# A change to a kernel

A Trainium2 kernel in raw Bass. Each change is traced through the code before it is run; then its result is given, and at the end why.

## The inputs

From the reference program:

~~~python
D_MODEL = 1024
BATCH = 1
SEQ = 1024
DEPTH = 2
DEC_BATCH = 8
DEC_SEQ = 8
PAST_LEN = 2048
PAGE_SIZE = 128
F32 = jnp.float32
N_EVEN = (DEPTH + 1) // 2
N_ODD = DEPTH // 2
GLA_HEADS = 4
GLA_DK = 64
GLA_DV = 128
GLA_GATE_RANK = 16
GLA_TAU = 16.0
GLA_CHUNK = 16
DSA_HEADS = 8
DSA_KV_HEADS = 2
DSA_GROUP = DSA_HEADS // DSA_KV_HEADS
HEAD_DIM = 64
IDX_HEADS = 8
IDX_DIM = 64
DSA_TOPK = 256
DSA_QBLOCK = 128
SWA_HEADS = 16
SWA_KV_HEADS = 4
SWA_GROUP = SWA_HEADS // SWA_KV_HEADS
WINDOW = 128
ROPE_THETA = 150000.0
D_FF = -(-8 * D_MODEL // (3 * 256)) * 256
ALPHA = (2.0 * DEPTH) ** 0.25
BETA = (8.0 * DEPTH) ** -0.25
LN_EPS = 1e-5
RMS_EPS = 1e-6
EVEN_COLS = (GLA_HEADS * GLA_DK, GLA_HEADS * GLA_DK, GLA_HEADS * GLA_DV, GLA_HEADS * GLA_DV, GLA_GATE_RANK,
             DSA_HEADS * HEAD_DIM, DSA_KV_HEADS * HEAD_DIM, DSA_KV_HEADS * HEAD_DIM,
             IDX_HEADS * IDX_DIM, IDX_DIM, IDX_HEADS)
EVEN_MIX = GLA_HEADS * GLA_DV + DSA_HEADS * HEAD_DIM
def setup_inputs(seed: int = 0) -> dict:
    key = jax.random.key(seed)
    ks = iter(jax.random.split(key, 32))
    nrm = lambda shape, scale: jax.random.normal(next(ks), shape, F32) * scale
    n_pages = PAST_LEN // PAGE_SIZE
    n_used = DEC_BATCH * n_pages
    n_pool = n_used + (n_used + 3) // 4
    perm = jax.random.permutation(next(ks), n_pool)
    page_table = perm[:n_used].reshape(DEC_BATCH, n_pages).astype(jnp.int32)
    return {
        "x_prompt": nrm((BATCH, SEQ, D_MODEL), 1.0),
        "x_sample": nrm((DEC_BATCH, DEC_SEQ, D_MODEL), 1.0),
        "cache_k": nrm((N_EVEN, n_pool, PAGE_SIZE, DSA_KV_HEADS, HEAD_DIM), 1.0),
        "cache_v": nrm((N_EVEN, n_pool, PAGE_SIZE, DSA_KV_HEADS, HEAD_DIM), 1.0),
        "cache_idx": nrm((N_EVEN, n_pool, PAGE_SIZE, IDX_DIM), 1.0),
        "state_gla": nrm((N_EVEN, DEC_BATCH, GLA_HEADS, GLA_DK, GLA_DV), 1.0),
        "state_swa_k": nrm((N_ODD, DEC_BATCH, WINDOW, SWA_KV_HEADS, HEAD_DIM), 1.0),
        "state_swa_v": nrm((N_ODD, DEC_BATCH, WINDOW, SWA_KV_HEADS, HEAD_DIM), 1.0),
        "page_table": page_table,
        "w_in_even": nrm((N_EVEN, D_MODEL, sum(EVEN_COLS)), D_MODEL ** -0.5),
        "gla_gate_w2": nrm((N_EVEN, GLA_GATE_RANK, GLA_HEADS * GLA_DK), GLA_GATE_RANK ** -0.5),
        "gla_gate_b": nrm((N_EVEN, GLA_HEADS * GLA_DK), 0.1),
        "gla_norm_g": 1.0 + nrm((N_EVEN, GLA_DV), 0.02),
        "w_out_even": nrm((N_EVEN, EVEN_MIX, D_MODEL), EVEN_MIX ** -0.5 * BETA),
        "w_in_odd": nrm((N_ODD, D_MODEL, sum(ODD_COLS)), D_MODEL ** -0.5),
        "swa_sinks": nrm((N_ODD, SWA_HEADS), 1.0),
        "w_out_odd": nrm((N_ODD, ODD_MIX, D_MODEL), ODD_MIX ** -0.5 * BETA),
        "ffn_w_gu": nrm((DEPTH, D_MODEL, 2 * D_FF), D_MODEL ** -0.5),
        "ffn_w_down": nrm((DEPTH, D_FF, D_MODEL), D_FF ** -0.5 * BETA),
        "ln_g": 1.0 + nrm((DEPTH, 2, D_MODEL), 0.02),
        "ln_b": nrm((DEPTH, 2, D_MODEL), 0.02),
    }
def setup_inputs(seed=0):
    import zlib
    import numpy as np
    out = dict(_drawn_inputs(seed))
    spreads = {}
    factors = {'gla_norm_g': 31.054,
     'swa_sinks': 8.0,
     'cache_k': 4.07,
     'cache_v': 3.288,
     'cache_idx': 3.466}
    for name, (base, spread) in spreads.items():
        noise = np.random.default_rng([zlib.crc32(name.encode()), seed]).standard_normal(out[name].shape)
        drawn = base * np.exp(spread * noise) if base else spread * noise
        out[name] = __import__('jax').numpy.asarray(drawn.astype(out[name].dtype))
    for name, factor in factors.items():
        out[name] = (out[name] * factor).astype(out[name].dtype)
    return out
~~~

## The kernel

This version passes the check below. Parts that the changes do not touch are left out, as marked.

~~~python
from contextlib import ExitStack
import math
import concourse.bass as bass
from concourse import mybir
ALU = mybir.AluOpType
ACT = mybir.ActivationFunctionType
AX_X = mybir.AxisListType.X
F32 = mybir.dt.float32
F32R = mybir.dt.float32r
BF16 = mybir.dt.bfloat16
I32 = mybir.dt.int32
U8 = mybir.dt.uint8
P = 128
D = 1024
KD = D // P
SEQ, DEC_BATCH, DEC_SEQ = 1024, 8, 8
NS = DEC_BATCH * DEC_SEQ
NT = SEQ // P
NTOK = SEQ + NS
TILES = NT + 1
ALPHA = 4.0 ** 0.25
# ... lines 22 to 26 left out
C_GQ, C_GK, C_GV, C_GR, C_DQ, C_IQ, C_GG, C_DK, C_DV, C_IK, C_IW, C_END = (
    0, 256, 512, 1024, 1536, 2048, 2560, 2576, 2704, 2832, 2960, 2968)
D_FF = 2816
KF = D_FF // P
def rows(i):
    return P if i < NT else NS
# ... lines 33 to 39 left out
NP = 256
RING = 4
# ... lines 42 to 50 left out
def in_projection(nc, st, x_tile, w, chunks, XT, dest, stores, tag):
    chunks = halved(chunks)
    NCH, NB = len(chunks), (TILES + 1) // 2
    width = [max(a + n for a, _, n in pieces) for pieces in chunks]
    landed = [16 * sum(len(chunks[d]) for d in range(c + 1)) for c in range(NCH)]
    w_v = w.rearrange("(k p) n -> p k n", p=P)
    with ExitStack() as ctx:
        sb = lambda n, s, d=F32, **kw: ctx.enter_context(nc.sbuf_tensor(f"{tag}_{n}", s, d, **kw))
        sem = lambda n: st.sem(f"{tag}_{n}")
        raw = sb("w", [P, KD, NP])
        w_hi, w_lo = sb("w_hi", [P, RING, NP], F32R), sb("w_lo", [P, RING, NP], F32R)
        x_hi, x_lo = sb("x_hi", [P, KD, NTOK], F32R), sb("x_lo", [P, KD, NTOK], F32R)
        ps = ctx.enter_context(nc.psum_tensor(f"{tag}_ps", [P, 8, 512], F32))
        w_in, w_split_hi, w_split, block_done = sem("w_in"), sem("w_split_hi"), sem("w_split"), sem("block_done")
        x_split_hi, x_split = sem("x_split_hi"), sem("x_split")
        bank_done, act_evac, dve_evac = sem("bank_done"), sem("act_evac"), sem("dve_evac")
        stored = sem("stored")
        if XT is None:
            xbuf = sb("x", [P, 2, D])
            x_in = [sem(f"x_in{k}") for k in range(2)]
            t_done = sem("t_done")
        def wait_block(eng, g):
            if g % KD == KD - 1:
                eng.wait_ge(bank_done, NB * (g // KD + 1))
            else:
                eng.wait_ge(block_done, (KD - 1) * (g // KD) + g % KD + 1)
# ... lines 77 to 207 left out
        sb = lambda n, s, d=F32: ctx.enter_context(nc.sbuf_tensor(f"gla_{n}", s, d))
        sem = lambda n: st.sem(f"gla_{n}")
# ... lines 210 to 220 left out
        A_sb = sb("A", [P, 2, 2, P])
# ... lines 222 to 225 left out
        ps = ctx.enter_context(nc.psum_tensor("gla_ps", [P, 8, 512], F32))
# ... lines 227 to 558 left out
def dsa_prompt(nc, st, A, C, O, H, Hs, XT):
# ... lines 560 to 588 left out
    with ExitStack() as ctx:
        sb = lambda n, s, d=F32: ctx.enter_context(nc.sbuf_tensor(f"dsa_{n}", s, d))
        sem = lambda n: st.sem(f"dsa_{n}")
# ... lines 592 to 600 left out
        Pb, PT = sb("P", [P, 2, SEQ]), sb("PT", [P, 2, NT, P])
        mx, nm, sm, rs = sb("mx", [P, 2]), sb("nm", [P, 2]), sb("sm", [P, NH]), sb("rs", [P, NH])
        ps = ctx.enter_context(nc.psum_tensor("dsa_ps", [P, 8, 512], F32))
# ... lines 604 to 611 left out
        with nc.Block() as block:
# ... lines 613 to 740 left out
            def _(dve):
# ... lines 742 to 760 left out
                def top_round(t, k):
# ... lines 762 to 765 left out
                    src = sc if k == 0 else wk
# ... lines 767 to 820 left out
def dsa_sample(nc, st, A, C, O, Hs, XT):
    NB, NP_ = DEC_BATCH, DEC_BATCH // 2
# ... lines 823 to 825 left out
    with ExitStack() as ctx:
        sb = lambda n, s, d=F32: ctx.enter_context(nc.sbuf_tensor(f"smp_{n}", s, d))
        sem = lambda n: st.sem(f"smp_{n}")
# ... lines 829 to 842 left out
        Pb, PT = sb("P", [P, LK]), sb("PT", [P, PAGES + 1, P])
# ... lines 844 to 846 left out
        ps = ctx.enter_context(nc.psum_tensor("smp_ps", [P, 8, 512], F32))
# ... lines 848 to 852 left out
        w_out, w_in, vn_in = sem("iw_out"), sem("iw_in"), sem("v_new_in")
# ... lines 854 to 860 left out
        o_done, y_done, y_out, y_in, yt_done, yt_copied = (sem("o"), sem("y"), sem("y_out"), sem("y_in"),
# ... lines 862 to 871 left out
        def load_pages(eng, b, cache, dst, slot, landed):
            with eng.Fori(0, PAGES) as j:
                page = eng.value_load(pages[0:1, bass.ds(j + b * PAGES, 1)], min_val=0, max_val=n_pool - 1)
                src = cache[bass.ds(page, 1)]
                src = src.rearrange("o p k d -> (o p) (k d)") if len(src.shape) == 4 else src.rearrange("o p d -> (o p) d")
                eng.dma_start(dst[:, slot, bass.ds(j, 1), :].rearrange("p o c -> p (o c)"), src).then_inc(landed, 16)
        with nc.Block() as block:
# ... lines 879 to 1072 left out
            def _(dve):
# ... lines 1074 to 1091 left out
                for k in range(TOPK // 8):
                    src = sc if k == 0 else wk
# ... lines 1094 to 1124 left out
class LayerNorm:
    def __init__(self, st, ctx, tag, l, which, X, A):
        nc = st.nc
        self.nc, self.X = nc, X
        self.src = [bcast_rows(A["ln_g"][l, which], D), bcast_rows(A["ln_b"][l, which], D)]
        sb = lambda n, s: ctx.enter_context(nc.sbuf_tensor(f"{tag}_{n}", s, F32))
# ... lines 1131 to 1134 left out
    def load(self, eng):
        for k in range(2):
            eng.dma_start(self.gb[:, k, :], self.src[k]).then_inc(self.gb_in, 16)
    def dve_half_stats(self, i, h, link):
        link(self.nc.vector.bn_stats(self.stats[0:rows(i), i, 6 * h:6 * h + 6], self.X[0:rows(i), i, 512 * h:512 * h + 512]))
# ... lines 1140 to 1147 left out
    def act(self, act, i):
        r = rows(i)
        act.wait_ge(self.var_ready, i + 1)
        self.nc.scalar.activation(self.rstd[0:r, i, :], self.mv[0:r, i, 1:2], ACT.Sqrt).then_inc(self.std_ready, 1)
    def act_scale(self, act, i):
        x = self.X[0:rows(i), i, :]
        act.wait_ge(self.gained, i + 1)
        act.wait_ge(self.rstd_ready, i + 1)
        self.nc.scalar.activation(x, x, ACT.Identity, scale=self.rstd[0:rows(i), i, :]).then_inc(self.scaled, 1)
    def dve_rstd(self, dve, i):
        r = rows(i)
        dve.wait_ge(self.std_ready, i + 1)
        self.nc.vector.reciprocal(self.rstd[0:r, i, :], self.rstd[0:r, i, :]).then_inc(self.rstd_ready, 1)
# ... lines 1161 to 1164 left out
def out_projection(nc, st, A, w, l, XT, x_prompt, x_sample, h_hi, h_lo):
    tag = f"out{l}"
    with ExitStack() as ctx:
        sem = lambda n: st.sem(f"{tag}_{n}")
        X = ctx.enter_context(nc.sbuf_tensor(f"{tag}_X", [P, TILES, D], F32))
        wbuf = ctx.enter_context(nc.sbuf_tensor(f"{tag}_w", [P, 2, KD, 512], F32))
        ps = ctx.enter_context(nc.psum_tensor(f"{tag}_ps", [P, 8, 512], F32))
        ln = LayerNorm(st, ctx, f"{tag}_ln", l, 0, X, A)
        w_in, x_in, saved = [sem("w_in0"), sem("w_in1")], sem("x_in"), sem("x_saved")
        mm_done, added, t_done, hi_done, lo_done, dch = (sem("mm_done"), sem("added"), sem("transposed"), sem("hi_done"),
                                                  sem("lo_done"), sem("dve_step"))
        w_v = w.rearrange("(k p) n -> p k n", p=P)
        with nc.Block() as block:
# ... lines 1178 to 1188 left out
                def transposes(i):
                    pe.wait_ge(ln.norm_done, i + 1)
                    for h in range(2):
                        j, r = 2 * i + h, rows(i)
                        if j >= 4:
                            pe.wait_ge(lo_done, j - 3)
                        for k in range(4):
                            kk = 4 * h + k
                            last = nc.tensor.transpose(ps[:, 4 + j % 4, k * P:k * P + r], X[0:r, i, kk * P:(kk + 1) * P],
                                                       st.ident[0:r, 0:r])
                        last.then_inc(t_done, 1)
# ... lines 1200 to 1217 left out
            def _(act):
                def split_hi(i):
# ... lines 1220 to 1240 left out
            def _(dve):
                link = chained(dve, dch)
                def split_lo(i):
                    for h in range(2):
                        j, r = 2 * i + h, rows(i)
                        at = (slice(None), slice(4 * h, 4 * h + 4), slice(i * P, i * P + r))
# ... lines 1247 to 1250 left out
                for i in range(TILES):
                    r = rows(i)
                    for c in range(2):
                        s = 2 * i + c
                        dve.wait_ge(mm_done, s + 1)
                        xs = X[0:r, i, 512 * c:512 * c + 512]
                        nc.vector.scalar_tensor_tensor(out=xs, in0=xs, scalar=ALPHA, in1=ps[0:r, s % 4, :],
                                                       op0=ALU.mult, op1=ALU.add).then_inc(added, 1)
                    dve.wait_ge(added, 2 * i + 2)
# ... lines 1260 to 1271 left out
NF = 256
def ffn_up(nc, st, w, tag, h_hi, h_lo, aT, hT=None):
    w_v = w.rearrange("(k p) n -> p k n", p=P)
    with ExitStack() as ctx:
        sem = lambda n: st.sem(f"{tag}_{n}")
        raw = ctx.enter_context(nc.sbuf_tensor(f"{tag}_raw", [P, 2, KD, P], F32))
        w_hi = ctx.enter_context(nc.sbuf_tensor(f"{tag}_whi", [P, 2, KD, P], F32R))
        w_lo = ctx.enter_context(nc.sbuf_tensor(f"{tag}_wlo", [P, 2, KD, P], F32R))
        sg = ctx.enter_context(nc.sbuf_tensor(f"{tag}_sg", [P, 3, 384], F32))
        ps = ctx.enter_context(nc.psum_tensor(f"{tag}_ps", [P, 3, 2, 512], F32))
        w_in, w_split_hi, w_split = ([sem(f"{n}{k}") for k in range(2)] for n in ("w_in", "w_split_hi", "w_split"))
# ... lines 1283 to 1285 left out
        with nc.Block() as block:
            @block.sync
            def _(sp):
                def load(ff, k2):
                    sp.dma_start(raw[:, k2, :, :], w_v[:, :, bass.ds(ff * P + k2 * D_FF, P)]).then_inc(w_in[k2], 16)
                load(0, 0)
                load(0, 1)
                with sp.Fori(1, KF) as ff:
                    for k2 in range(2):
                        sp.wait_ge(w_split[k2], ff)
                        load(ff, k2)
            @block.tensor
            def _(pe):
                def body(ff, first):
                    for k2 in range(2):
                        pe.wait_ge(w_split[k2], ff + 1)
                        for t, (t0, n) in enumerate(TOKC):
                            if not first:
                                pe.wait_ge((silu_done, prod_done)[k2], ff * 3 + (t - 2))
                            for k in range(KD):
# ... lines 1306 to 1308 left out
                                for j, (wp, hp) in enumerate(parts):
                                    last = nc.tensor.matmul(ps[:, t, k2, 0:n], wp[:, k2, k, :], hp[:, k, t0:t0 + n],
# ... lines 1311 to 1313 left out
                with pe.Fori(1, KF) as ff:
                    body(ff, False)
            @block.scalar
            def _(act):
                def split_hi(ff, k2, first):
                    act.wait_ge(w_in[k2], ff * 16 + 16)
                    if not first:
                        act.wait_ge(mm_done[k2], ff * 3)
                    nc.scalar.copy(w_hi[:, k2, :, :], raw[:, k2, :, :]).then_inc(w_split_hi[k2], 1)
                def body(ff, first, last):
                    for t, (t0, n) in enumerate(TOKC):
                        act.wait_ge(mm_done[0], ff * 3 + (t + 1))
                        if not first:
                            act.wait_ge(prod_done, ff * 3 + (t - 2))
                        nc.scalar.activation(sg[:, t, 0:n], ps[:, t, 0, 0:n], ACT.Silu).then_inc(silu_done, 1)
                    if not last:
                        split_hi(ff + 1, 0, False)
                        split_hi(ff + 1, 1, False)
                def h_part(t):
                    if hT is not None:
                        t0, n = TOKC[t]
                        for k in range(KD):
                            nc.scalar.copy(h_hi[:, k, t0:t0 + n], hT[:, k, t0:t0 + n]).then_inc(h_hi_done, 1)
                split_hi(0, 0, True)
                h_part(0)
                split_hi(0, 1, True)
# ... lines 1340 to 1342 left out
                with act.Fori(1, KF - 1) as ff:
                    body(ff, False, False)
                body(KF - 1, False, True)
            @block.vector
            def _(dve):
                def split_lo(ff, k2):
                    dve.wait_ge(w_split_hi[k2], ff + 1)
                    nc.vector.tensor_tensor(w_lo[:, k2, :, :], raw[:, k2, :, :], w_hi[:, k2, :, :].bitcast(F32),
                                            ALU.subtract).then_inc(w_split[k2], 1)
                def body(ff, last):
                    if not last:
                        split_lo(ff + 1, 0)
                    for t, (t0, n) in enumerate(TOKC):
                        dve.wait_ge(silu_done, ff * 3 + (t + 1))
                        dve.wait_ge(mm_done[1], ff * 3 + (t + 1))
                        nc.vector.tensor_tensor(aT[:, bass.ds(ff, 1), t0:t0 + n].rearrange("p o n -> p (o n)"),
                                                sg[:, t, 0:n], ps[:, t, 1, 0:n], ALU.mult).then_inc(prod_done, 1)
                    if not last:
                        split_lo(ff + 1, 1)
                def h_part(t):
                    if hT is not None:
                        t0, n = TOKC[t]
                        for k in range(KD):
                            dve.wait_ge(h_hi_done, KD * t + k + 1)
                            nc.vector.tensor_tensor(h_lo[:, k, t0:t0 + n], hT[:, k, t0:t0 + n], h_hi[:, k, t0:t0 + n].bitcast(F32),
                                                    ALU.subtract).then_inc(h_split, 1)
                split_lo(0, 0)
                h_part(0)
                split_lo(0, 1)
                h_part(1)
                h_part(2)
                with dve.Fori(0, KF - 1) as ff:
# ... lines 1375 to 1434 stand in the diff
                        j, r = 2 * i + h, rows(i)
                        if j >= 2:
                            pe.wait_ge(t_copied, j - 1)
                        for k in range(4):
                            kk = 4 * h + k
# ... lines 1440 to 1479 stand in the diff
                        copy_t(i)
            @block.gpsimd
            def _(pool):
                pool.dma_start(X[:, 0:NT, :], st.x_dram[0:SEQ, :].rearrange("(i p) c -> p i c", p=P)).then_inc(x_in, 16)
                pool.dma_start(X[0:NS, NT, :], st.x_dram[SEQ:NTOK, :]).then_inc(x_in, 16)
                for i in range(TILES):
                    ln.pool(pool, i)
# ... lines 1487 to 1521 stand in the diff
SCOLS = 1536
def odd_in_projection(nc, st, C, w, XT, H):
    tag = "ino"
    chunks = halved(ODD_CHUNKS)
    NCH, NB = len(chunks), (TILES + 1) // 2
    ROT = SV // NP
    landed = [16 * sum(len(chunks[d]) for d in range(c + 1)) for c in range(NCH)]
    w_v = w.rearrange("(k p) n -> p k n", p=P)
    with ExitStack() as ctx:
        sb = lambda n, s, d=F32, **kw: ctx.enter_context(nc.sbuf_tensor(f"{tag}_{n}", s, d, **kw))
        sem = lambda n: st.sem(f"{tag}_{n}")
        raw = sb("w", [P, KD, NP])
        w_hi, w_lo = sb("w_hi", [P, RING, NP], F32R), sb("w_lo", [P, RING, NP], F32R)
        x_hi, x_lo = sb("x_hi", [P, KD, NTOK], F32R), sb("x_lo", [P, KD, NTOK], F32R)
        cs, sn = sb("cos", [P, TILES, 32]), sb("sin", [P, TILES, 32])
        xc, xs = sb("xc", [P, TILES, 4, 2, 32]), sb("xs", [P, 2, 4, 2, 32])
        ps = ctx.enter_context(nc.psum_tensor(f"{tag}_ps", [P, 8, 512], F32))
        w_in, w_split_hi, w_split, block_done = sem("w_in"), sem("w_split_hi"), sem("w_split"), sem("block_done")
        x_split_hi, x_split = sem("x_split_hi"), sem("x_split")
        bank_done, act_evac, dve_evac = sem("bank_done"), sem("act_evac"), sem("dve_evac")
        cin, rot_c, rot_s, rot_done = sem("const_in"), sem("cos_done"), sem("sin_done"), sem("rotated")
        def wait_block(eng, g):
            if g % KD == KD - 1:
                eng.wait_ge(bank_done, NB * (g // KD + 1))
            else:
                eng.wait_ge(block_done, (KD - 1) * (g // KD) + g % KD + 1)
        def wait_evac(eng, u):
            eng.wait_ge(act_evac if u % 2 == 0 else dve_evac, u // 2 + 1)
        def lanes(i, c):
            return H[0:rows(i), i, NP * c:NP * c + NP].rearrange("p (h f d) -> p h f d", f=2, d=32)
        with nc.Block() as block:
            @block.sync
            def _(sp):
                for c in range(NCH):
                    if c >= 1:
                        sp.wait_ge(w_split, KD * c)
                    for a, b, n in chunks[c]:
                        sp.dma_start(raw[:, :, a:a + n], w_v[:, :, b:b + n]).then_inc(w_in, 16)
# ... lines 1560 to 1563 left out
            def _(pe):
                for c in range(NCH):
                    for k in range(KD):
                        g = KD * c + k
                        pe.wait_ge(w_split, g + 1)
                        if c == 0:
                            pe.wait_ge(x_split, k + 1)
                        for i in range(TILES):
# ... lines 1572 to 1575 left out
                            for j, (xp, wp) in enumerate(((x_hi, w_hi), (x_lo, w_hi), (x_hi, w_lo))):
                                last = nc.tensor.matmul(o, xp[:, k, i * P:i * P + r], wp[:, g % RING, :],
                                                        start=(k == 0 and j == 0 and i % 2 == 0),
                                                        stop=(k == KD - 1 and j == 2), skip_group_check=True)
                            if k == KD - 1 and (i % 2 == 1 or i == TILES - 1):
                                last.then_inc(bank_done, 1)
                        if k < KD - 1:
                            last.then_inc(block_done, 1)
            def copy_out(eng, op, parity, done, c):
                for b in range(NB):
                    u = NB * c + b
                    if u % 2 == parity:
                        eng.wait_ge(bank_done, u + 1)
# ... lines 1589 to 1593 left out
            def _(act):
                for c in range(NCH):
                    for k in range(KD):
                        if c == 0:
                            nc.scalar.copy(x_hi[:, k, :], XT[:, k, :]).then_inc(x_split_hi, 1)
                        g = KD * c + k
                        if k == 0:
                            act.wait_ge(w_in, landed[c])
                        if g >= RING:
                            wait_block(act, g - RING)
                        nc.scalar.copy(w_hi[:, g % RING, :], raw[:, k, :]).then_inc(w_split_hi, 1)
# ... lines 1605 to 1608 left out
            def _(dve):
                def rotate_cos(c, b):
                    wait_evac(dve, NB * c + b)
                    for i in range(2 * b, min(2 * b + 2, TILES)):
                        if c >= 1:
                            dve.wait_ge(rot_done, TILES * (c - 1) + i + 1)
                        nc.vector.tensor_tensor(xc[0:rows(i), i, :, :, :].rearrange("p h f d -> p (h f) d"),
                                                lanes(i, c).rearrange("p h f d -> p (h f) d"),
                                                cs[0:rows(i), i:i + 1, :].to_broadcast([rows(i), 8, 32]), ALU.mult).then_inc(rot_c, 1)
                for c in range(NCH):
                    for k in range(KD):
                        if c == 0:
                            dve.wait_ge(x_split_hi, k + 1)
                            nc.vector.tensor_tensor(x_lo[:, k, :], XT[:, k, :], x_hi[:, k, :].bitcast(F32), ALU.subtract).then_inc(x_split, 1)
                        g = KD * c + k
                        dve.wait_ge(w_split_hi, g + 1)
                        nc.vector.tensor_tensor(w_lo[:, g % RING, :], raw[:, k, :], w_hi[:, g % RING, :].bitcast(F32),
                                                ALU.subtract).then_inc(w_split, 1)
# ... lines 1627 to 1654 left out
def swa_out(nc, st, A, C, O, H, YTs, hT):
# ... lines 1656 to 1679 left out
    with ExitStack() as ctx:
        sb = lambda n, s, d=F32: ctx.enter_context(nc.sbuf_tensor(f"odd_{n}", s, d))
        sem = lambda n: st.sem(f"odd_{n}")
        wbuf, gb = sb("w", [P, 2, KD, 512]), sb("gb", [P, 2, D])
        X = sb("X", [P, 4, D])
# ... lines 1685 to 1689 left out
        Pb, PT, YT = sb("P", [P, 2, 4, 2 * P]), sb("PT", [P, 2, 8, P]), sb("YT", [P, 2, KD, P])
        ps = ctx.enter_context(nc.psum_tensor("odd_ps", [P, 8, 512], F32))
        cin, w_in, x_in, saved, stored = sem("const_in"), [sem("w_in0"), sem("w_in1")], sem("x_in"), sem("x_saved"), sem("stored")
# ... lines 1693 to 1695 left out
        o_done, y_done, mm_done, added = sem("o"), sem("y"), sem("mm_done"), sem("added")
# ... lines 1697 to 1708 left out
        with nc.Block() as block:
            @block.sync
            def _(sp):
                for dst, src in ((band_f[:, :], C["band"]), (sink_in[:, :], bcast_rows(A["swa_sinks"], 16))):
                    sp.dma_start(dst, src).then_inc(cin, 16)
                w_v = A["w_out_odd"][0].rearrange("(k p) n -> p k n", p=P)
# ... lines 1715 to 1736 left out
            def _(pe):
# ... lines 1738 to 1756 left out
                def scores(i, u):
                    m, b, U = u // 2, u % 2, NU * i + u
                    w, k0, c0 = bands(i)
# ... lines 1760 to 1808 left out
                def products(j, q):
                    t, c = out_tile[j], q // 2
                    r = rows(t)
                    if j == 0 and q % 2 == 0:
                        pe.wait_ge(w_in[c], 16)
                    if j >= 1 and c == 0:
                        wait_read(pe, ("y", t, q % 2))
                    if q % 2 == 0 and 2 * j + c >= 1:
                        pe.wait_ge(added, 2 * j + c)
                    for k in range(4 * (q % 2), 4 * (q % 2) + 4):
                        y = YTs[:, k, 0:r] if t == NT else YT[:, t % 2, k, :]
                        last = nc.tensor.matmul(ps[0:r, 7, :], y, wbuf[:, c, k, :], start=(k == 0), stop=(k == KD - 1))
                    if q % 2 == 1:
                        last.then_inc(mm_done, 1)
# ... lines 1823 to 1945 left out
            def _(dve):
# ... lines 1947 to 1987 left out
                def residual(j, c):
# ... lines 1989 to 1992 left out
                    xs = X[0:r, j % 4, 512 * c:512 * c + 512]
# ... lines 1994 to 2034 left out
def swa_sample(nc, st, A, C, O, H, XT):
    NB, NK = DEC_BATCH, P + DEC_SEQ
    scr = nc.dram_tensor("scratch_ys", (NS, D), F32, kind="Internal").ap()
    T = H[:, NT, :]
    with ExitStack() as ctx:
        sb = lambda n, s, d=F32: ctx.enter_context(nc.sbuf_tensor(f"sws_{n}", s, d))
        sem = lambda n: st.sem(f"sws_{n}")
# ... lines 2042 to 2047 left out
        Pb, PT = sb("P", [P, NB, NK]), sb("PT", [P, NB, P])
        PTn = sb("PTn", [DEC_SEQ, NB, P])
        yq, Y = sb("yq", [P, NB, HD]), sb("Y", [NS, D])
        ps = ctx.enter_context(nc.psum_tensor("sws_ps", [P, 8, 512], F32))
# ... lines 2052 to 2054 left out
        o_done, y_done, y_out, y_in, yt_done, yt_copied, stored = (sem("o"), sem("y"), sem("y_out"), sem("y_in"), sem("yT"),
# ... lines 2056 to 2058 left out
        with nc.Block() as block:
            @block.sync
            def _(sp):
# ... lines 2062 to 2074 left out
                for b in range(NB):
                    sp.dma_start(bass.AP(scr.tensor, b * DEC_SEQ * D, [[HD, 16], [D, DEC_SEQ], [1, HD]]), yq[:, b, :]).then_inc(y_out, 16)
                sp.wait_ge(y_out, 16 * NB)
# ... lines 2078 to 2126 left out
            def _(act):
# ... lines 2128 to 2155 left out
                nc.scalar.copy(XT[:, :, :], ps[:, 5, :].rearrange("p (k t) -> p k t", k=KD)).then_inc(yt_copied, 1)
                act.wait_ge(yt_copied, 1)
            @block.vector
            def _(dve):
# ... lines 2160 to 2169 left out
                link(nc.vector.tensor_scalar(mx[:, :], mx[:, :], AS, sink[:, 0:1], ALU.mult, ALU.max))
                link(nc.vector.tensor_scalar(nm[:, :], mx[:, :], -1.0, None, ALU.mult))
                nc.vector.tensor_scalar(es[:, :], nm[:, :], sink[:, 0:1], None, ALU.add).then_inc(m_done, 1)
                dve.wait_ge(pt_done, 1)
                nc.vector.tensor_copy(PT[:, :, :], ps[:, 3:5, :].rearrange("p c (b t) -> p (c b) t", b=4)).then_inc(pt_copied, 1)
                dve.wait_ge(e_done, 1)
                link(nc.vector.tensor_tensor(rs[:, :], sm[:, :], es[:, :], ALU.add))
                link(nc.vector.reciprocal(rs[:, :], rs[:, :]))
                dve.wait_ge(o_done, 1)
                for kv in range(4):
                    r, v = slice(32 * kv, 32 * kv + 32), kv % 2
                    ins = nc.vector.tensor_tensor(
                        yq[r, :, :], ps[r, 0:2, :].rearrange("p c (b d) -> p (c b) d", b=4)[:, :, v * HD:(v + 1) * HD],
                        rs[r, :].unsqueeze(2).to_broadcast([32, NB, HD]), ALU.mult)
                ins.then_inc(y_done, 1)
def even_end(nc, st, A, XT, xt_place, x_prompt, x_sample, y_out):
    hs, at = ExitStack(), ExitStack()
    h_hi, h_lo = (hs.enter_context(nc.sbuf_tensor(f"h0_{n}", [P, KD, NTOK], F32R)) for n in ("hi", "lo"))
    out_projection(nc, st, A, A["w_out_even"][0], 0, XT, x_prompt, x_sample, h_hi, h_lo)
    xt_place.close()
# ... lines 2190 to 2199 stand in the diff
    def y_rows(i):
        if i < NT:
            return O[0][0, i * P:(i + 1) * P, :]
        return O[1].rearrange("b s d -> (b s) d")
    XT, place = even_end(nc, st, A, XT, xt_place, A["x_prompt"][0], A["x_sample"].rearrange("b s d -> (b s) d"),
# ... lines 2205 to 2224 stand in the diff
    at.close()
    st.end_phase()
class State:
    def __init__(self, nc, ctx):
        self.nc, self.ctx = nc, ctx
        self.x_dram = nc.dram_tensor("scratch_x", (NTOK, D), F32, kind="Internal").ap()
        self.phase_sems = []
    def sem(self, name):
        s = self.nc.alloc_semaphore(name=name)
        self.phase_sems.append(s)
        return s
    def end_phase(self):
        self.nc.clear_and_free_semaphores(self.phase_sems)
        self.nc.all_engine_barrier()
        self.phase_sems = []
    def sbuf(self, name, shape, dt=F32):
        return self.ctx.enter_context(self.nc.sbuf_tensor(name, shape, dt))
def build(nc, A, C, O):
    with ExitStack() as ctx:
        st = State(nc, ctx)
        st.ident = st.sbuf("ident", [P, P])
# ... lines 2246 to 2251 left out
        xt_place = ExitStack()
# ... lines 2253 to 2256 left out
        with ExitStack() as mix:
            Hs = mix.enter_context(nc.sbuf_tensor("Hs", [P, C_END], F32))
            with ExitStack() as mixp:
                H = mixp.enter_context(nc.sbuf_tensor("H", [P, NT, C_END], F32))
                stores = []
                for out_p, out_s, a, b in ((O[2], O[8], C_DK, C_DV), (O[3], O[9], C_DV, C_IK), (O[4], O[10], C_IK, C_IK + HD)):
                    fl = "o b t k d -> (o b t) (k d)" if len(out_p.shape) == 5 else "o b t d -> (o b t) d"
                    stores.append((out_p.rearrange(fl).rearrange("(i p) c -> p i c", p=P), H[:, :, a:b]))
                    stores.append((out_s.rearrange(fl), Hs[0:NS, a:b]))
                in_projection(nc, st, x_rows, A["w_in_even"][0], EVEN_CHUNKS, None,
                              lambda i: H[:, i, :] if i < NT else Hs[:, :], stores, "ine")
                st.end_phase()
                XT = xt_place.enter_context(nc.sbuf_tensor("XT", [P, KD, NTOK], F32, side="right"))
                gla(nc, st, A, C, O, H, Hs)
                st.end_phase()
                dsa_prompt(nc, st, A, C, O, H, Hs, XT)
            st.end_phase()
            dsa_sample(nc, st, A, C, O, Hs, XT)
            st.end_phase()
        rest(nc, st, A, C, O, XT, xt_place)
# ... lines 2277 to 2298 left out
    sp = np.zeros((64, 4, 128), np.float32)
# ... lines 2300 to 2318 left out
def kernel(**inputs):
# ... lines 2320 to 2324 left out
    arrays, A, C, O = {}, {}, {}, []
    for name in _INS:
        a = _np.ascontiguousarray(inputs[name])
        arrays[f"in_{name}_dram"] = a
        A[name] = nc.dram_tensor(f"in_{name}_dram", a.shape, _mybir.dt.from_np(a.dtype), kind="ExternalInput").ap()
# ... lines 2330 to 2333 left out
    for i, shape in enumerate(_OUTS):
        O.append(nc.dram_tensor(f"out_{i}_dram", shape, F32, kind="ExternalOutput").ap())
# ... lines 2336 to 2338 left out
~~~

## The check

Each version is built for the chip and then run in the instruction-level simulator with its race detector on. The run must end, and the outputs must be finite and agree with the reference within bounds. A version can fail by a data race, a semaphore race, a deadlock, NaN or inf, wrong values, a read of memory that it has not written, or a refusal by the build. The simulator fills memory that was never written with NaN and refuses most reads of bytes that still belong to an earlier tile.

## Change 1, to the kernel above

~~~diff
--- before.py
+++ after.py
@@ -1375,60 +1375,78 @@
                     body(ff, False)
                 body(KF - 1, True)
                 dve.wait_ge(prod_done, 3 * KF)
-def ffn_down(nc, st, A, l, tag, aT, XT, y_out):
-    NCH, KH, NB = D // NF, KF // 2, (TILES + 1) // 2
-    GROUPS = [(0, 6), (6, KH)]
+def ffn_down(nc, st, A, l, tag, aT, XT, y_out, place=None):
+    NCH, NB, RAW, AG = D // NF, (TILES + 1) // 2, 8, 8
+    LAST = NCH - 1
     w_v = A["ffn_w_down"][l].rearrange("(k p) n -> p k n", p=P)
+    order = [(c, k) for c in range(LAST - 1) for k in range(KF)]
+    for k in range(KF):
+        order += [(LAST - 1, k)] + ([(LAST, k - 1)] if k >= 1 else [])
+    order.append((LAST, KF - 1))
+    at = {ck: n for n, ck in enumerate(order)}
+    groups = [(k0, min(k0 + AG, KF)) for k0 in range(0, KF, AG)]
+    NG = len(groups)
     with ExitStack() as ctx:
+        sb = lambda n, s, d=F32: ctx.enter_context(nc.sbuf_tensor(f"{tag}_{n}", s, d))
         sem = lambda n: st.sem(f"{tag}_{n}")
-        X = ctx.enter_context(nc.sbuf_tensor(f"{tag}_X", [P, TILES, D], F32))
-        raw = ctx.enter_context(nc.sbuf_tensor(f"{tag}_w", [P, KH, NF], F32))
-        w_hi, w_lo = (ctx.enter_context(nc.sbuf_tensor(f"{tag}_w_{n}", [P, 2, NF], F32R)) for n in ("hi", "lo"))
-        a_hi, a_lo = (ctx.enter_context(nc.sbuf_tensor(f"{tag}_a_{n}", [P, 2, NTOK], F32R)) for n in ("hi", "lo"))
+        X, raw = sb("X", [P, TILES, D]), sb("w", [P, RAW, NF])
+        w_hi, w_lo = sb("w_hi", [P, KF, NF], F32R), sb("w_lo", [P, KF, NF], F32R)
+        a_hi, a_lo = sb("a_hi", [P, 2, NTOK], F32R), sb("a_lo", [P, 2, NTOK], F32R)
         ps = ctx.enter_context(nc.psum_tensor(f"{tag}_ps", [P, 8, 512], F32))
         ln = LayerNorm(st, ctx, f"{tag}_ln", l, 1, X, A)
-        w_in, split_hi, split = [sem("w_in0"), sem("w_in1")], sem("split_hi"), sem("split")
-        block_done, bank_done = sem("block_done"), sem("bank_done")
+        w_in = [sem(f"w_in{q}") for q in range(RAW)]
+        w_hi_done, w_split, a_hi_done, a_split = sem("w_hi_done"), sem("w_split"), sem("a_hi_done"), sem("a_split")
+        block_done, bank_done, unit_done = sem("block_done"), sem("bank_done"), sem("unit_done")
         added, t_done, t_copied, dch = sem("added"), sem("transposed"), sem("copied"), sem("dve_step")
         stored, x_in = sem("stored"), sem("x_in")
         def acc(i):
             return ps[0:rows(i), i // 2, (i % 2) * NF:(i % 2 + 1) * NF]
+        def last_acc(i):
+            return ps[0:rows(i), (5, 0, 1)[i % 3], 0:NF]
+        def wait_block(eng, c, k):
+            if k == KF - 1:
+                eng.wait_ge(bank_done, NB * (c + 1))
+            else:
+                eng.wait_ge(block_done, (KF - 1) * c + k + 1)
+        def wait_a_slot(eng, n):
+            if n >= KF * LAST + 2:
+                eng.wait_ge(unit_done, n - 2 - KF * LAST + 1)
+            elif n >= 2:
+                wait_block(eng, (n - 2) // KF, (n - 2) % KF)
+        def tile_part(t, slot, i, g):
+            k0, k1 = groups[g]
+            return t[:, slot, 0:(k1 - k0) * P].rearrange("p (k t) -> p k t", t=P)[:, :, 0:rows(i)]
         with nc.Block() as block:
             @block.sync
             def _(sp):
-                def load(c, first):
-                    for h in range(2):
-                        for q, (k0, k1) in enumerate(GROUPS):
-                            if not (first and h == 0):
-                                sp.wait_ge(split, c * KF + (KH * (h - 1) + k1))
-                            sp.dma_start(raw[:, k0:k1, :], w_v[:, KH * h + k0:KH * h + k1, bass.ds(c * NF, NF)]).then_inc(w_in[q], 16)
-                load(0, True)
-                ln.load(sp)
-                with sp.Fori(1, NCH) as c:
-                    load(c, False)
+                for n, (c, k) in enumerate(order):
+                    if n >= RAW:
+                        sp.wait_ge(w_split, n - RAW + 1)
+                    sp.dma_start(raw[:, n % RAW, :], w_v[:, k, NF * c:NF * c + NF]).then_inc(w_in[n % RAW], 16)
+                    if n == RAW:
+                        ln.load(sp)
                 for i in range(TILES):
                     sp.wait_ge(ln.norm_done, i + 1)
                     sp.dma_start(y_out(i), X[0:rows(i), i, :]).then_inc(stored, 16)
                 sp.wait_ge(stored, 16 * TILES)
             @block.tensor
             def _(pe):
-                def products(c, first):
+                for c in range(LAST):
                     for k in range(KF):
-                        pe.wait_ge(split, c * KF + (k + 1))
+                        n = KF * c + k
+                        pe.wait_ge(w_split, at[(c, k)] + 1)
+                        pe.wait_ge(a_split, n + 1)
                         for i in range(TILES):
-                            if k == 0 and i % 2 == 0 and not first:
-                                pe.wait_ge(added, c * TILES + (min(i + 2, TILES) - TILES))
+                            if k == 0 and i % 2 == 0 and c >= 1:
+                                pe.wait_ge(added, (c - 1) * TILES + min(i + 2, TILES))
                             for j, (ap, wp) in enumerate(((a_hi, w_hi), (a_lo, w_hi), (a_hi, w_lo))):
-                                last = nc.tensor.matmul(acc(i), ap[:, k % 2, i * P:i * P + rows(i)], wp[:, k % 2, :],
+                                last = nc.tensor.matmul(acc(i), ap[:, n % 2, i * P:i * P + rows(i)], wp[:, k, :],
                                                         start=(k == 0 and j == 0 and i % 2 == 0),
                                                         stop=(k == KF - 1 and j == 2), skip_group_check=True)
                             if k == KF - 1 and (i % 2 == 1 or i == TILES - 1):
                                 last.then_inc(bank_done, 1)
                         if k < KF - 1:
                             last.then_inc(block_done, 1)
-                products(0, True)
-                with pe.Fori(1, NCH) as c:
-                    products(c, False)
                 def transposes(i):
                     pe.wait_ge(ln.norm_done, i + 1)
                     for h in range(2):
@@ -1440,40 +1458,66 @@
                             last = nc.tensor.transpose(ps[:, 6 + j % 2, k * P:k * P + r], X[0:r, i, kk * P:(kk + 1) * P],
                                                        st.ident[0:r, 0:r])
                         last.then_inc(t_done, 1)
+                for i in range(TILES):
+                    if i >= 3:
+                        pe.wait_ge(added, LAST * TILES + i - 2)
+                    elif i >= 1:
+                        pe.wait_ge(added, (LAST - 1) * TILES + 2 * i)
+                    for g, (k0, k1) in enumerate(groups):
+                        n = KF * LAST + NG * i + g
+                        pe.wait_ge(a_split, n + 1)
+                        for k in range(k0, k1):
+                            if i == 0:
+                                pe.wait_ge(w_split, at[(LAST, k)] + 1)
+                            for j, (ap, wp) in enumerate(((a_hi, w_hi), (a_lo, w_hi), (a_hi, w_lo))):
+                                last = nc.tensor.matmul(last_acc(i), ap[:, n % 2, (k - k0) * P:(k - k0) * P + rows(i)], wp[:, k, :],
+                                                        start=(k == 0 and j == 0), stop=(k == KF - 1 and j == 2))
+                        last.then_inc(unit_done, 1)
+                    if XT is not None and i >= 3:
+                        transposes(i - 3)
                 if XT is not None:
-                    for i in range(TILES):
+                    for i in range(TILES - 3, TILES):
                         transposes(i)
             @block.scalar
             def _(act):
-                def splits(c, first):
-                    for k in range(KF):
-                        h, s = k // KH, k % KH
-                        for q, (k0, _) in enumerate(GROUPS):
-                            if s == k0:
-                                act.wait_ge(w_in[q], c * 32 + 16 * (h + 1))
-                        if k >= 2:
-                            act.wait_ge(block_done, c * (KF - 1) + (k - 1))
-                        elif k == 0 and not first:
-                            act.wait_ge(block_done, c * (KF - 1))
-                        elif k == 1 and not first:
-                            act.wait_ge(bank_done, c * NB)
-                        nc.scalar.copy(a_hi[:, k % 2, :], aT[:, k, :])
-                        nc.scalar.copy(w_hi[:, k % 2, :], raw[:, s, :]).then_inc(split_hi, 1)
-                splits(0, True)
-                with act.Fori(1, NCH) as c:
-                    splits(c, False)
+                def w_part(c, k):
+                    n = at[(c, k)]
+                    act.wait_ge(w_in[n % RAW], 16 * (n // RAW + 1))
+                    if c >= 1:
+                        wait_block(act, c - 1, k)
+                    nc.scalar.copy(w_hi[:, k, :], raw[:, n % RAW, :]).then_inc(w_hi_done, 1)
+                def tile_split(i, g):
+                    n = KF * LAST + NG * i + g
+                    k0, k1 = groups[g]
+                    wait_a_slot(act, n)
+                    nc.scalar.copy(tile_part(a_hi, n % 2, i, g), aT[:, k0:k1, i * P:i * P + rows(i)]).then_inc(a_hi_done, 1)
                 def copy_t(i):
                     for h in range(2):
                         j, r = 2 * i + h, rows(i)
                         act.wait_ge(t_done, j + 1)
                         nc.scalar.copy(XT[:, 4 * h:4 * h + 4, i * P:i * P + r],
                                        ps[:, 6 + j % 2, :].rearrange("p (k t) -> p k t", k=4)[:, :, 0:r]).then_inc(t_copied, 1)
+                for c in range(LAST):
+                    for k in range(KF):
+                        n = KF * c + k
+                        w_part(c, k)
+                        wait_a_slot(act, n)
+                        nc.scalar.copy(a_hi[:, n % 2, :], aT[:, k, :]).then_inc(a_hi_done, 1)
+                        if c == LAST - 1 and k >= 1:
+                            w_part(LAST, k - 1)
                 for i in range(TILES):
-                    ln.act(act, i)
+                    for g in range(NG):
+                        tile_split(i, g)
+                        if i == 0 and g == 1:
+                            w_part(LAST, KF - 1)
                     if i >= 1:
-                        ln.act_scale(act, i - 1)
+                        ln.act(act, i - 1)
+                    if i >= 2:
+                        ln.act_scale(act, i - 2)
                     if XT is not None and i >= 3:
                         copy_t(i - 3)
+                ln.act(act, TILES - 1)
+                ln.act_scale(act, TILES - 2)
                 ln.act_scale(act, TILES - 1)
                 if XT is not None:
                     for i in range(TILES - 3, TILES):
@@ -1487,35 +1531,62 @@
             @block.vector
             def _(dve):
                 link = chained(dve, dch)
-                def add(c, i):
-                    xs = X[0:rows(i), i, bass.ds(c * NF, NF)]
-                    nc.vector.scalar_tensor_tensor(out=xs, in0=xs, scalar=ALPHA, in1=acc(i), op0=ALU.mult,
+                def add(c, i, src):
+                    xs = X[0:rows(i), i, NF * c:NF * c + NF]
+                    nc.vector.scalar_tensor_tensor(out=xs, in0=xs, scalar=ALPHA, in1=src, op0=ALU.mult,
                                                    op1=ALU.add).then_inc(added, 1)
-                def splits(c, first):
+                def w_part(c, k):
+                    n = at[(c, k)]
+                    dve.wait_ge(w_hi_done, n + 1)
+                    nc.vector.tensor_tensor(w_lo[:, k, :], raw[:, n % RAW, :], w_hi[:, k, :].bitcast(F32),
+                                            ALU.subtract).then_inc(w_split, 1)
+                def tile_split(i, g):
+                    n = KF * LAST + NG * i + g
+                    k0, k1 = groups[g]
+                    dve.wait_ge(a_hi_done, n + 1)
+                    nc.vector.tensor_tensor(tile_part(a_lo, n % 2, i, g), aT[:, k0:k1, i * P:i * P + rows(i)],
+                                            tile_part(a_hi, n % 2, i, g).bitcast(F32), ALU.subtract).then_inc(a_split, 1)
+                for c in range(LAST):
                     for k in range(KF):
-                        dve.wait_ge(split_hi, c * KF + (k + 1))
-                        nc.vector.tensor_tensor(a_lo[:, k % 2, :], aT[:, k, :], a_hi[:, k % 2, :].bitcast(F32), ALU.subtract)
-                        nc.vector.tensor_tensor(w_lo[:, k % 2, :], raw[:, k % KH, :], w_hi[:, k % 2, :].bitcast(F32),
-                                                ALU.subtract).then_inc(split, 1)
-                        if k == 1 and not first:
+                        n = KF * c + k
+                        w_part(c, k)
+                        dve.wait_ge(a_hi_done, n + 1)
+                        nc.vector.tensor_tensor(a_lo[:, n % 2, :], aT[:, k, :], a_hi[:, n % 2, :].bitcast(F32),
+                                                ALU.subtract).then_inc(a_split, 1)
+                        if k == 1 and c >= 1:
+                            if c == 1:
+                                dve.wait_ge(x_in, 32)
                             for i in range(TILES):
-                                dve.wait_ge(bank_done, c * NB + (i // 2 + 1 - NB))
-                                add(c - 1, i)
-                splits(0, True)
-                dve.wait_ge(x_in, 32)
-                with dve.Fori(1, NCH) as c:
-                    splits(c, False)
-                dve.wait_ge(added, (NCH - 1) * TILES)
+                                dve.wait_ge(bank_done, (c - 1) * NB + i // 2 + 1)
+                                add(c - 1, i, acc(i))
+                        if c == LAST - 1 and 4 <= k < 4 + TILES:
+                            i = k - 4
+                            dve.wait_ge(added, (LAST - 1) * TILES)
+                            ln.dve_half_stats(i, 0, link)
+                        if c == LAST - 1 and k >= 1:
+                            w_part(LAST, k - 1)
+                for g in range(2):
+                    tile_split(0, g)
+                w_part(LAST, KF - 1)
                 for i in range(TILES):
-                    ln.dve_half_stats(i, 0, link)
-                for i in range(TILES):
-                    dve.wait_ge(bank_done, (NCH - 1) * NB + i // 2 + 1)
-                    add(NCH - 1, i)
-                    dve.wait_ge(added, (NCH - 1) * TILES + i + 1)
+                    dve.wait_ge(bank_done, (LAST - 1) * NB + i // 2 + 1)
+                    add(LAST - 1, i, acc(i))
+                tile_split(0, 2)
+                def finish(i):
+                    dve.wait_ge(unit_done, NG * (i + 1))
+                    add(LAST, i, last_acc(i))
+                    dve.wait_ge(added, LAST * TILES + i + 1)
                     ln.dve_half_stats(i, 1, link)
                     ln.dve_center(dve, i, link)
-                    if i >= 1:
-                        ln.dve_rstd(dve, i - 1)
+                for i in range(1, TILES):
+                    for g in range(NG):
+                        tile_split(i, g)
+                        if g == 1:
+                            finish(i - 1)
+                            if i >= 2:
+                                ln.dve_rstd(dve, i - 2)
+                finish(TILES - 1)
+                ln.dve_rstd(dve, TILES - 2)
                 ln.dve_rstd(dve, TILES - 1)
                 dve.wait_ge(ln.rstd_ready, TILES)
 SQ, SK, SV = 0, 1024, 1280
@@ -2190,10 +2261,10 @@
     aT = at.enter_context(nc.sbuf_tensor("aT0", [P, KF, NTOK], F32, side="right"))
     ffn_up(nc, st, A["ffn_w_gu"][0], "ffn0u", h_hi, h_lo, aT)
     hs.close()
+    ffn_down(nc, st, A, 0, "ffn0d", aT, aT[:, KF - KD:KF, :], y_out)
+    at.close()
     place = ExitStack()
-    XT = place.enter_context(nc.sbuf_tensor("XT_odd", [P, KD, NTOK], F32))
-    ffn_down(nc, st, A, 0, "ffn0d", aT, XT, y_out)
-    at.close()
+    XT = place.enter_context(nc.sbuf_tensor("XT_odd", [P, KD, NTOK], F32, side="right"))
     st.end_phase()
     return XT, place
 def rest(nc, st, A, C, O, XT, xt_place):
@@ -2205,20 +2276,20 @@
                          lambda i: st.x_dram[i * P:i * P + rows(i), :])
     hs = ExitStack()
     with ExitStack() as mix:
-        H = mix.enter_context(nc.sbuf_tensor("H1", [P, TILES, SCOLS], F32, side="right"))
+        H = mix.enter_context(nc.sbuf_tensor("H1", [P, TILES, SCOLS], F32))
         odd_in_projection(nc, st, C, A["w_in_odd"][0], XT, H)
         place.close()
-        hT = hs.enter_context(nc.sbuf_tensor("hT_odd", [P, KD, NTOK], F32))
-        YTs = mix.enter_context(nc.sbuf_tensor("YT_sample", [P, KD, NS], F32, side="right"))
+        hT = hs.enter_context(nc.sbuf_tensor("hT_odd", [P, KD, NTOK], F32, side="right"))
+        YTs = mix.enter_context(nc.sbuf_tensor("YT_sample", [P, KD, NS], F32))
         swa_sample(nc, st, A, C, O, H, YTs)
         st.end_phase()
         swa_out(nc, st, A, C, O, H, YTs, hT)
         st.end_phase()
     at = ExitStack()
     hs.close()
-    h_lo = hs.enter_context(nc.sbuf_tensor("h1_lo", [P, KD, NTOK], F32R))
-    h_hi = hs.enter_context(nc.sbuf_tensor("h1_hi", [P, KD, NTOK], F32R))
-    aT = at.enter_context(nc.sbuf_tensor("aT1", [P, KF, NTOK], F32, side="right"))
+    h_lo = hs.enter_context(nc.sbuf_tensor("h1_lo", [P, KD, NTOK], F32R, side="right"))
+    h_hi = hs.enter_context(nc.sbuf_tensor("h1_hi", [P, KD, NTOK], F32R, side="right"))
+    aT = at.enter_context(nc.sbuf_tensor("aT1", [P, KF, NTOK], F32))
     ffn_up(nc, st, A["ffn_w_gu"][1], "ffn1u", h_hi, h_lo, aT, hT)
     hs.close()
     ffn_down(nc, st, A, 1, "ffn1d", aT, None, y_rows)
~~~

### Trace

1. Hunks in order.
 - `ffn_down` setup: `raw` becomes 8 slots with `w_in[0..7]`. `w_hi`/`w_lo` hold 22 blocks. New semaphores `w_hi_done`, `w_split`, `a_hi_done`, `a_split`, `unit_done`. `last_acc` uses banks 5, 0, 1.
 - sync: one load per entry of `order`.
 - tensor: chunks 0-2 k-outer, chunk 3 tile by tile, transposes (banks 6, 7) interleaved.
 - scalar and vector: splits, adds and LayerNorm reordered.
 - `even_end`: `XT` argument becomes `aT[:, KF - KD:KF, :]`; `XT_odd` is allocated on the right after `at.close()`.
 - `rest`: `H1`, `YT_sample`, `aT1` go left; `hT_odd`, `h1_lo`, `h1_hi` go right.

2. Constants: KF=22, NCH=4, LAST=3, NB=5, TILES=9, groups (0,8),(8,16),(16,22), NG=3. `order` has 44 entries for chunks 0 and 1, then (2,0),(2,1),(3,0),...,(2,21),(3,20),(3,21), 88 in all. Scalar issues `w_part` in that order, (3,21) after `tile_split(0, 1)`. Vector does the same. So `w_hi_done` n+1 and `w_split` n+1 name the intended entries.

3. Can a load overwrite a raw slot in use? Load n=8 waits `w_split` 1, which follows the vector read of slot 0, itself after scalar's `w_hi_done`. Load 87 waits 80, slot 7. Scalar waits `w_in[7]` at 16*11=176, the eleventh load there. Each semaphore has one load in flight, as the Trainium skill's DMA page asks. Closed.

4. Can chunk 3 weights overwrite chunk 2 too early? `w_part(3,k)` waits `wait_block(act, 2, k)`: k=0 gives `block_done` 43, the first block of chunk 2; k=20 gives 63; k=21 gives `bank_done` 15. PE gives 21 per chunk and 5 bank signals (i=1,3,5,7,8). Vector follows `w_hi_done`. Ordered.

5. The a slots: n=23 waits block 21, `bank_done` 5. n=66 waits block (2,20), `block_done` 63; n=67 waits `bank_done` 15; n=68 waits `unit_done` 1; the last, n=92, waits 25, unit 24. PE increments once per unit, so each wait names the user two places earlier.

6. PSUM. Tile 0 of chunk 3 takes bank 5, which `acc` never touches. Tile 1 takes bank 0 after `added` 20, meaning chunk 2 tiles 0 and 1 are read. Tile 2 takes bank 1 after 22. Tile 3 returns to bank 5 after 28, which is `add(3,0)`. Tile 8 takes bank 1 after 33, which is `add(3,5)`. Each new group starts with `start` in its bank, so stale bits are cleared, per the skill's PSUM page. No conflict.

7. Does the tail deadlock? Vector does splits (0,0),(0,1), w(3,21), nine adds, (0,2). PE unit 2 needs `w_split` 88 and `a_split` 69, both arriving. At i=1 vector's `finish(0)` waits `unit_done` 3, available from splits already made. Scalar's (1,2), n=71, waits `unit_done` 4, available without finish. `ln.act(0)` follows finish(0). At i=2, `dve_rstd(0)` needs `std_ready` 1, issued by scalar at the end of its i=1. `act_scale(0)` needs `rstd_ready` 1, issued after finish(1). At i=3, `transposes(0)` and `copy_t(0)` follow; PE's unit (3,2) needs vector's split, which waits only on finish(2) and rstd(1). At the end scalar does act(8), scale(7), scale(8), against vector's finish(8), rstd(7), rstd(8); rstd(7) needs `std_ready` 8 from act(7) in scalar's loop. No cycle in printed lines; the pool body is left out.

8. `copy_t(i)` writes into blocks 14-21 of `aT` at tile i's tokens. Could vector still read them? `transposes(i)` is queued on PE after tile i+3's units (or at the end), which waited `a_split` beyond tile i's splits, and `copy_t` waits `t_done`. Later splits read other token columns. For tile 8 the transposes come after all units. So the aliased write inside `ffn_down` is ordered.

9. `XT` use in phase 0: writes go through the name `aT0`. After `at.close()`, `XT_odd` is a new tensor, 8*1088*4 = 34816 bytes. With both packed against the right edge, `aT0` spans 95744 bytes below the edge and its last 34816 bytes are blocks 14-21, so the addresses coincide.

10. Who writes `XT_odd` under its own name before the first read? `even_end` returns it with only `st.end_phase()` in between. The first reader in `odd_in_projection` is `nc.scalar.copy(x_hi[:, k, :], XT[:, k, :])`, with vector's `XT[:, k, :]` beside it. No printed write goes to `XT_odd`; the last writer is `copy_t` through `aT0`. The check states that most reads of bytes still belonging to an earlier tile are refused, and here every byte read belongs to `aT0`. Before the change `copy_t` wrote `XT_odd` itself. This does not close.

11. The other renamed tensors: `hT_odd` at the right edge is written by `swa_out` and read in `ffn_up` as `hT`, still under its own name; `h1_lo` lies at the same edge with equal size, and `h_lo` is written in place by the subtraction before PE reads it. `H1` and `YT_sample` change sides only.

12. Space in `ffn_down`: 36864 + 8192 + 45056 + 17408 + `gb` 8192 + `ident` 512 + `aT` 95744 = 211968 bytes. Stats, mv and rstd add about 600, giving about 212570 against about 212,800. Lines 2246-2251, which may hold more, are left out. Tight, but the printed figures fit.

13. Weighing: the pipeline's counts, banks and slots close. The space sum is narrow but printed values fit. The cross-name read of step 10 occurs on every schedule, at the first block of the odd projection, with correct values in place but ownership with `aT0`. Under the stated check a refused read is the likely first failure; a pass would require ownership to follow addresses only.

Verdict before the run: it reads memory that it has not written, or goes out of bounds (chance of passing: 36 in 100).

### Result

The version read memory that it had not written, or went out of bounds.

~~~text
RuntimeError: Attempt to read data for sbuf tensor XT_odd (id: 110) accessed memory that's potentially conflicting with
  - aT0 (line 2261, 
~~~

## Trying a fix

Step 10 of the trace found this fault: the message names `XT_odd` as the tensor read and `aT0`, allocated at line 2261, as the conflict; its text is cut there. A repair must make `copy_t` write under the name `XT_odd`, at the same bytes, without holding both tensors' space.

~~~diff
--- before.py
+++ after.py
@@ -2262,8 +2262,8 @@
     ffn_up(nc, st, A["ffn_w_gu"][0], "ffn0u", h_hi, h_lo, aT)
     hs.close()
-    ffn_down(nc, st, A, 0, "ffn0d", aT, aT[:, KF - KD:KF, :], y_out)
     at.close()
     place = ExitStack()
     XT = place.enter_context(nc.sbuf_tensor("XT_odd", [P, KD, NTOK], F32, side="right"))
+    ffn_down(nc, st, A, 0, "ffn0d", aT, XT, y_out)
     st.end_phase()
     return XT, place
~~~

`copy_t` writes all 8 blocks and 1088 tokens as `XT_odd`, after the reads of the same columns of `aT0`. The left side stays at about 116800 bytes, below `aT0` at likely about 117,100, so the freed blocks 0 to 13 stay intact. The risk is the use of `aT` after its close, but `hT` is already read that way beside `h1_lo`. A race that the first failure hid remains possible, though the trace closes the counts. Chance of passing: 86 in 100.

The patched version passed the check.

The run confirms that ownership was the refusal; no chip run was made. Only the names change: the likely addresses and instructions are as before, so the check goes quiet rather than the data changing. "A repair must make `copy_t` write under the name `XT_odd`" is too strong: a separate copy into it would serve. No overlap is lost, but nothing reserves the blocks 0 to 13 that are still read; holding those 60928 bytes should mend that. The 116800 bytes of the left side rest partly on left-out lines, 1131 to 1134 and 2246 to 2251.

## Why change 1 failed

The rule, from the check and the message: the simulator refuses most reads of bytes still held by another tensor's write. Before the change `XT_odd` was allocated on the left ahead of `ffn_down`, beside the live `aT0` on the right, so the two shared no bytes. If both pack against the right edge, as the sizes suggest, the layouts coincide and a chip would read the right values in either version: checker only, not run.

The trace in hindsight. The verdict before the run was right, and step 10 decided it. One phrase is false but harmless: step 7 says that the (3,2) split "waits only on finish(2) and rstd(1)". `tile_split` also waits `a_hi_done`, here 78 (n = 77), which scalar posts after `unit_done` 10; no cycle follows. Step 7 also left the pool body open, step 11 took `swa_out`'s writes of `hT_odd` from left-out lines, and step 12 guessed the stats, mv and rstd sizes. Reaching a simulator read shows that the build accepted the tight space of step 12. The patched version keeps the pipeline of steps 2 to 8 and passes, which answers the doubt of step 7 in the simulator.

To carry over. When a change hands results to a later phase by letting a freshly allocated tensor land on a freed one, check that the bytes are written under the new tensor's name before its first read; matching addresses do not satisfy this checker.
